# A change to a kernel

A Trainium2 kernel in raw Bass. Each change is traced through the code before it is run; then its result is given, and at the end why.

## The inputs

From the reference program:

~~~python
D_MODEL = 1024
BATCH = 1
SEQ = 256
DEPTH = 2
HEAD_DIM = 64
N_BRANCH = 4
BRANCH_WIDTH = D_MODEL // N_BRANCH
N_META = 16
BLOCK = 128
N_FRONT_PAD = BLOCK - N_META
SB_HEADS = BRANCH_WIDTH // HEAD_DIM
GLA_HEADS = BRANCH_WIDTH // HEAD_DIM
GLA_DK = HEAD_DIM // 2
GLA_DV = HEAD_DIM
GLA_LOW_RANK = 16
GLA_GATE_NORMALIZER = 16.0
ML_HEADS = BRANCH_WIDTH // HEAD_DIM
ML_DH = HEAD_DIM
CONV_WIDTH = 4
RET_HEADS = BRANCH_WIDTH // HEAD_DIM
RET_DH = HEAD_DIM
D_FF = -(-8 * D_MODEL // (3 * 256)) * 256
ROPE_BASE = 10000.0
NORM_EPS = 1e-6
IN_SPLIT_SIZES = (
    BRANCH_WIDTH, BRANCH_WIDTH, BRANCH_WIDTH,
    GLA_HEADS * GLA_DK, GLA_HEADS * GLA_DK, GLA_HEADS * GLA_DV,
    GLA_HEADS * GLA_DV, GLA_LOW_RANK,
    2 * BRANCH_WIDTH, BRANCH_WIDTH, ML_HEADS, ML_HEADS, BRANCH_WIDTH,
    BRANCH_WIDTH, BRANCH_WIDTH, BRANCH_WIDTH, BRANCH_WIDTH,
    N_BRANCH * D_MODEL,
)
IN_WIDTH = sum(IN_SPLIT_SIZES)
kernel_name = "hybrid_sb_gla_mlstm_retnet_block"
def setup_inputs(seed: int = 0) -> dict:
    key = jax.random.key(seed)
    ks = jax.random.split(key, 24)
    def nrm(k, shape, scale):
        return jax.random.normal(k, shape, F32) * scale
    def gain(k, shape):
        return 1.0 + 0.02 * jax.random.normal(k, shape, F32)
    return {
        'x': nrm(ks[0], (BATCH, SEQ, D_MODEL), 1.0),
        'meta_tokens': nrm(ks[1], (N_META, D_MODEL), 1.0),
        'norm_mix_pre': gain(ks[2], (DEPTH, D_MODEL)),
        'norm_mix_post': gain(ks[3], (DEPTH, D_MODEL)),
        'norm_ffn_pre': gain(ks[4], (DEPTH, D_MODEL)),
        'norm_ffn_post': gain(ks[5], (DEPTH, D_MODEL)),
        'w_in': nrm(ks[6], (DEPTH, D_MODEL, IN_WIDTH), D_MODEL ** -0.5),
        'gla_w_gate_up': nrm(ks[7], (DEPTH, GLA_LOW_RANK, GLA_HEADS * GLA_DK), GLA_LOW_RANK ** -0.5),
        'gla_b_gate': nrm(ks[8], (DEPTH, GLA_HEADS * GLA_DK), 0.1),
        'gla_norm': gain(ks[9], (DEPTH, GLA_HEADS * GLA_DV)),
        'ml_conv': nrm(ks[10], (DEPTH, CONV_WIDTH, 2 * BRANCH_WIDTH), CONV_WIDTH ** -0.5),
        'ml_b_i': nrm(ks[11], (DEPTH, ML_HEADS), 0.1),
        'ml_b_f': jnp.linspace(3.0, 6.0, ML_HEADS, dtype=F32)[None, :] + nrm(ks[12], (DEPTH, ML_HEADS), 0.1),
        'ml_norm': gain(ks[13], (DEPTH, BRANCH_WIDTH)),
        'ret_norm': gain(ks[14], (DEPTH, BRANCH_WIDTH)),
        'w_branch': nrm(ks[15], (DEPTH, N_BRANCH, BRANCH_WIDTH, D_MODEL), BRANCH_WIDTH ** -0.5),
        'b_merge': nrm(ks[16], (DEPTH, N_BRANCH, D_MODEL), 0.1),
        'w_out': nrm(ks[17], (DEPTH, D_MODEL, D_MODEL), D_MODEL ** -0.5),
        'ffn_w_gate': nrm(ks[18], (DEPTH, D_MODEL, D_FF), D_MODEL ** -0.5),
        'ffn_w_up': nrm(ks[19], (DEPTH, D_MODEL, D_FF), D_MODEL ** -0.5),
        'ffn_w_down': nrm(ks[20], (DEPTH, D_FF, D_MODEL), D_FF ** -0.5),
    }
def setup_inputs(seed=0):
    import zlib
    import numpy as np
    out = dict(_drawn_inputs(seed))
    spreads = {}
    factors = {'norm_ffn_post': 2.962,
     'gla_norm': 16.744,
     'ml_b_i': 64.0,
     'ml_norm': 18.404,
     'ret_norm': 18.164}
    for name, (base, spread) in spreads.items():
        noise = np.random.default_rng([zlib.crc32(name.encode()), seed]).standard_normal(out[name].shape)
        drawn = base * np.exp(spread * noise) if base else spread * noise
        out[name] = __import__('jax').numpy.asarray(drawn.astype(out[name].dtype))
    for name, factor in factors.items():
        out[name] = (out[name] * factor).astype(out[name].dtype)
    return out
~~~

## The kernel

This version passes the check below. Parts that the changes do not touch are left out, as marked.

~~~python
import itertools
from contextlib import ExitStack
import numpy as np
import concourse.bass as bass
from concourse import mybir
F32 = mybir.dt.float32
F32R = mybir.dt.float32r
ALU = mybir.AluOpType
ACT = mybir.ActivationFunctionType
ds = bass.ds
P = 128
D = 1024
KT = D // P
DEPTH = 2
META = 16
SEQ = 256
T = META + SEQ
HEADS = 4
HD = 64
DFF = 2816
FT = DFF // P
EPS = 1e-6
GLA_NORMALIZER = 16.0
NEG = -1e30
KB1, KB2 = META, META + P
SCW = 3 * P
# ... lines 27 to 30 left out
R_MIXPRE, R_MIXPOST, R_FFNPRE, R_FFNPOST, R_BGATE, R_GLAN, R_MLN, R_RETN, R_CONV, R_BMERGE = (
    0, 8, 16, 24, 32, 33, 35, 37, 39, 55)
NPAR = 87
# ... lines 34 to 38 left out
MIX_NO = {name: n for n, (name, _, _) in enumerate(MIX)}
TILES_OF = {"small": 1, "two": 2}
TURNS = ("mv", "gv", "rv", "sbv")
# ... lines 42 to 60 stand in the diff
    c["ident"][:] = np.eye(P)
    c["mean"][:] = 1.0 / D
    c["negtri"][:] = -(p[:, None] >= p[None, :]).astype(float)
    c["negones"][:] = -1
    c["eps"][:] = EPS
    r, head = p % 32, p // 32
# ... lines 67 to 70 left out
    q0 = np.arange(T)[None, :]
# ... lines 72 to 77 left out
    for h in range(HEADS):
        c["decay"][:, h * SCW:(h + 1) * SCW] = np.where(le, np.exp(log_gamma[h] * (q - p[:, None])), 0) / 8
    c["decay0"][:] = np.where(le0, np.exp(log_gamma[head][:, None] * (q0 - r[:, None])), 0) / 8
    half = HD // 2
    freq = (10000.0 ** (-np.arange(half, dtype=np.float32) / half)).astype(np.float32)
# ... lines 83 to 98 stand in the diff
           ("group", "gr"), ("load_tables", 1), ("conv", 0), ("group", "rg"), ("load_tables", 2), ("conv", 1), ("group", "gqk"),
           ("conv", 2), ("group", "rq"), ("conv", 3), ("group", "rk"), ("conv_silu",),
           ("group", "mv"), ("rot", 0), ("rot", 1),
# ... lines 102 to 135 left out
BEHIND = {
# ... lines 137 to 148 left out
    13: [("values", 2, 1), ("ret_scores0",), ("ret_scores", 0)],
    14: [("ret_scores", 1)],
# ... lines 151 to 162 stand in the diff
    29: [("branch", 3)],
    30: [("branch", 4)],
# ... lines 165 to 168 left out
def logit_place(j):
    pair, n = divmod(j // 2, 4)
# ... lines 171 to 175 left out
ROUND_AHEAD = 4
REST_AHEAD = 3
WARM_START, WARM_FIRST, WARM_NORM, WARM_PRE = 8, 4, 4, 3
RING, NORM_BANK = (0, 1, 2, 3), 5
# ... lines 180 to 184 left out
def plan_tiles():
    first, signal, place = [], [], []
# ... lines 187 to 205 left out
        turn = itertools.cycle(RING[:2])
# ... lines 207 to 238 left out
def build(nc, x, meta_tokens, norm_mix_pre, norm_mix_post, norm_ffn_pre, norm_ffn_post, w_in, gla_w_gate_up,
          gla_b_gate, gla_norm, ml_conv, ml_b_i, ml_b_f, ml_norm, ret_norm, w_branch, b_merge, w_out,
          ffn_w_gate, ffn_w_up, ffn_w_down, consts, out):
    TILE, SIGNAL, PLACE, TILE_OUT = plan_tiles()
    with ExitStack() as ctx:
        def sb(name, shape, dt=F32):
            return ctx.enter_context(nc.sbuf_tensor(name, shape, dt))
        def sem(name):
            return ctx.enter_context(nc.semaphore(name))
# ... lines 248 to 253 left out
        xh = sb("xh", [P, KT, T], F32R)
        xl = sb("xl", [P, KT, T], F32R)
        const = sb("const", [P, CONST_W])
        par = sb("par", [P, DEPTH, NPAR])
# ... lines 258 to 264 stand in the diff
        cut = {}
        at = 0
        for n, w in CONSTS:
            cut[n] = const[:, at:at + w]
            at += w
        def c3(name, n):
            return cut[name].rearrange("p (a b) -> p a b", a=n)
        def region(name, words):
            return ctx.enter_context(nc.sbuf_tensor(name, [P, words], F32))
# ... lines 274 to 299 left out
        M = dict(zip([n for n, _ in mix_spec], made))
        conv_at = b0 + sum(room(s) for _, s in mix_spec[:4])
        made, end = tenants(conv_at, [(n, s, F32) for n, s in gla_spec])
        M.update(zip([n for n, _ in gla_spec], made))
        assert end <= conv_at + 4 * 4 * (T + 3)
        (yh,), e1 = tenants(b0, [("yh", [P, 8, T], F32R)])
        (yl,), _ = tenants(e1, [("yl", [P, 8, T], F32R)])
# ... lines 307 to 314 left out
        (osq,), _ = tenants(b0, [("osq", [P, 6, T], F32)])
        (prows,), _ = tenants(b0, [("prows", [NPAR, DEPTH, P], F32)])
        (otok,), _ = tenants(b0, [("otok", [P, 2, D], F32)])
        banks = ctx.enter_context(nc.psum_tensor("banks", [P, 8, 512], F32))
        sc = [banks[:, 2 + i, :] for i in range(2)]
        ex, k0, e0, ops = (banks[:, 4 + i, :] for i in range(4))
        z_banks = [*sc, ex, e0]
        def meta_values(mix, pair):
# ... lines 323 to 332 stand in the diff
        branch_loaded = [sem(f"branch_loaded{i}") for i in range(2)]
        hi_ready, lo_ready = sem("hi_ready"), sem("lo_ready")
        half_used, tile_done = sem("half_used"), sem("tile_done")
        bank_free = [sem(f"bank_free{i}") for i in range(8)]
        first_loaded, const_loaded, par_loaded, par_late, meta_loaded, misc_set, bias_loaded = (
            sem(n) for n in ("first_loaded", "const_loaded", "par_loaded", "par_late", "meta_loaded", "misc_set", "bias_loaded"))
        x_loaded = [sem(f"x_loaded{i}") for i in range(2)]
        sq_ready = [[sem(f"sq_ready{n}_l{i}") for n in range(4)] for i in range(DEPTH)]
        out_rows, out_stored = sem("out_rows"), sem("out_stored")
        pair_done = sem("pair_done")
# ... lines 343 to 357 stand in the diff
         sb_keep, sb_p, ml_w, o_ready, o_free, den_dve, osq_ready,
         y_step, yh_ready, yl_ready, gates_ready, branch_free,
         half_ready, merge_step, mh_ready, ml_ready, ah_ready, al_ready, turn_ready, turn_free) = (per_layer(n) for n in names)
        G_MIX = [l * GROUPS for l in range(DEPTH)]
        G_LOGIT = [g + len(MIX) for g in G_MIX]
# ... lines 363 to 378 left out
        def bank_of(t):
            return banks[:, PLACE[t][0], :]
# ... lines 381 to 386 left out
        def wait_taken(eng, t, i=0, step=0):
            free, n, per = uses_of(t, step)
            eng.wait_ge(free, n + 1 + i * per)
        def group_tile(l, name):
            return TILE[l][("group", name)]
# ... lines 392 to 394 left out
                    parts[name](l, *which)
        def wait_h(eng, l, n, k):
# ... lines 397 to 402 stand in the diff
        PARAM_ROWS = [(r, src.rearrange("l (a p) -> a l p", p=P)) for r, src in (
            (R_MIXPRE, norm_mix_pre), (R_MIXPOST, norm_mix_post), (R_FFNPRE, norm_ffn_pre), (R_FFNPOST, norm_ffn_post),
# ... lines 405 to 412 left out
        def _(sp):
            def load(g, src, i=0, step=0, nk=KT):
                if g >= 2:
                    sp.wait_ge(hi_ready, 2 * (g - 1) + i * (2 * step))
                    sp.wait_ge(lo_ready, 2 * (g - 1) + i * (2 * step))
# ... lines 418 to 423 stand in the diff
                             x[0].rearrange("(b p) n -> p b n", p=P)[:, :, n * 512:n * 512 + 512]).then_inc(x_loaded[n], 16)
            load_rows(sp, PARAM_ROWS[4:7], par_loaded)
            for l in range(DEPTH):
                g = G_MIX[l]
                for name, c, kind in MIX:
                    if kind == "small":
                        load(g, cols(w_in[l], C_CODE, 32))
                        sp.dma_start(raw[g % 2][:, :, 32:64], cols(w_in[l], C_MI, 32)).then_inc(small_loaded, 16)
# ... lines 432 to 437 stand in the diff
                wo = w_out[l].rearrange("(k p) m -> p k m", p=P)
                wg = ffn_w_gate[l].rearrange("(k p) m -> p k m", p=P)
# ... lines 440 to 461 left out
            for n in range(4):
                half, b = n // 2, n % 2
# ... lines 464 to 468 left out
        def _(pe):
# ... lines 470 to 488 left out
            def features(t, g, c, mh, ml, q0, i=0, step=0):
                wh, wl = use_half(g, c, i, step)
                ps = open_tile(t, i, 2 * step)
                f = half_cols(g, c)
                for k in range(KT):
                    last = product(ps[:, 0:T - q0], wh[:, k, f], wl[:, k, f], mh[:, k, q0:], ml[:, k, q0:],
                                   k == 0, k == KT - 1)
                close_tile(last, t)
# ... lines 497 to 516 left out
            def mean_square(l, n, q0):
                t = TILE[l][f"norm{n}"]
                ps = open_tile(t)
                def tile(k):
                    pe.wait_ge(sq_ready[l][n], k + 1)
                    last = mm(ps[:, 0:T - q0], cut["mean"], sq[:, k, q0:], start=k == 0, stop=k == KT - 1)
# ... lines 523 to 533 left out
            def mean_square_first():
                t = TILE[0]["norm0"]
                ps = open_tile(t)
                pe.wait_ge(ss_ready, 10)
                mm(ps[:, 0:META], cut["mean"][0:META, :], sq[0:META, 0, 0:META], start=True, stop=True)
                for b, at in enumerate((KB1, KB2)):
                    for n in range(2):
                        last = mm(ps[:, at:at + P], cut["mean"], sq[:, 1 + 2 * b + n, 0:P], start=n == 0, stop=n == 1)
                close_tile(last, t)
            def first(l):
                g, t = G_MIX[l], group_tile(l, "small")
                assert MIX_NO["small"] == 0 and MIX_NO["mqk0"] == 1 and group_tile(l, "mqk0") == t + 1
                together([(t, g, 0), (t + 1, g + 1, 0), (t + 2, g + 1, 1)], in_step(FIRST_LAGS[l]), xh, xl, 0,
                         lambda k: pe.wait_ge(xh_ready[l], k + 1), lambda k: pe.wait_ge(xl_ready[l], k + 1))
# ... lines 548 to 554 stand in the diff
                    wait_taken(pe, group_tile(l, name) + j)
                if 0 < n < 3:
                    pe.wait_ge(turn_free[l], 2 * n)
                if n == 3:
                    pe.wait_ge(e0_free[l], 1)
                    wait_taken(pe, group_tile(l, "mqk0") + 1)
                ps, ps0 = turn_banks(name)
                for b, tok in enumerate((KB1, KB2)):
                    for j in range(2):
                        at = 256 * b + P * j
                        last = nc.tensor.transpose(ps[:, at:at + P], M["osb"][:, 2 * mix + j, tok:tok + P], cut["ident"])
                last.then_inc(turn_ready[l], 1)
                for j in range(2):
                    last = nc.tensor.transpose(ps0[0:META, P * j:P * j + P], M["osb"][:, 2 * mix + j, 0:META], cut["ident"])
                last.then_inc(turn_ready[l], 1)
            def gate(l):
                t = TILE[l][("gate",)]
# ... lines 572 to 586 stand in the diff
            def open_scores(l, mix, h):
                j = 4 * mix + h
# ... lines 589 to 595 left out
            def scores0(l, mix, qs, ks):
                d = open_scores0(l, mix)
                for h in range(HEADS):
                    i, rows = h // 2, head_rows[h]
                    last = mm(d[quad[h], 0:T], ks[rows, i, 0:32], qs[rows, i, :], start=True, stop=True)
                last.then_inc(k0_ready[l], 1)
            def scores(l, mix, i, qs, ks):
                dst = [open_scores(l, mix, 2 * i + h) for h in range(2)]
                for h in range(2):
                    mm(dst[h][:, 0:256], ks[head_rows[h], i, KB1:KB2], qs[head_rows[h], i, KB1:], start=True, stop=True)
                for h in range(2):
# ... lines 607 to 613 stand in the diff
                for h in (2 * i, 2 * i + 1):
# ... lines 615 to 620 stand in the diff
                    mm(k0[quad[h], 0:T], cut["negtri0"][quad[h], :], M["pt0"][quad[h], :], start=False, stop=False, skip_group_check=True)
                for h in heads:
                    mm(k0[quad[h], KB1:T], cut["negones"][:, 0:32], keep[:, h, 0:256], start=False, stop=False, skip_group_check=True)
# ... lines 624 to 631 left out
            def gla_scores0(l):
# ... lines 633 to 635 left out
                for h in range(HEADS):
                    mm(d[quad[h], 0:META], M["k00"][quad[h], :], M["q0"][quad[h], :], start=True, stop=True)
                    last = mm(d[quad[h], META:T], M["kr0"][quad[h], 0:32], M["qa"][quad[h], :], start=True, stop=True)
                last.then_inc(k0_ready[l], 1)
            def gla_scores(l, i):
                pe.wait_ge(ex_free[l], HEADS)
                dst = [open_scores(l, GLA, 2 * i + h) for h in range(2)]
                rows = [quad[2 * i + h] for h in range(2)]
# ... lines 644 to 649 left out
            def ml_exponent0(l):
                pe.wait_ge(ml_dve[l], 10)
                pe.wait_ge(e0_free[l], 1)
                for h in range(HEADS):
                    last = mm(e0[quad[h], 0:T], gl[:, 0:32], gr_rows[:, h, :], start=True, stop=True)
                last.then_inc(e0_ready[l], 1)
            def ml_exponent(l, h):
                pe.wait_ge(ex_free[l], HEADS + h)
                mm(ex[:, 0:256], gl[:, KB1:KB2], gr_rows[:, h, KB1:], start=True, stop=True)
                mm(ex[:, 256:SCW], gl[:, KB2:], gr_rows[:, h, KB2:], start=True, stop=True).then_inc(ex_ready[l], 1)
            def wait_p(l, mix, h):
                if mix == SB:
                    pe.wait_ge(sb_p0, l + 1)
                    pe.wait_ge(sb_p[l], h + 1)
                else:
                    pe.wait_ge(k0_free[l], mix + 1)
# ... lines 666 to 678 stand in the diff
                if n:
                    pe.wait_ge(o_free[l], n)
# ... lines 681 to 688 left out
                for h in heads:
                    last = mm(ops[head_rows[h], KB2:T], M["v"][:, 1, mix, h * HD:h * HD + HD], M["pt"][:, h, 256:SCW], start=False, stop=True)
# ... lines 691 to 701 left out
            def ret_scores0(l):
                pe.wait_ge(rot_done[l], 4)
                scores0(l, RET, M["rq"], M["rk"])
# ... lines 705 to 720 stand in the diff
                    pe.wait_ge(spread_free[l], 6)
                    pe.wait_ge(yh_ready[l], 8)
                    pe.wait_ge(yl_ready[l], 8)
                wh, wl = use_half(G_LOGIT[l] + at // 2, at % 2)
                c = at % 2 * P
                for pair in range(2):
# ... lines 727 to 729 left out
                    for n in (2 * pair, 2 * pair + 1):
                        for k in range(2):
                            last = product(branch_banks[j % 3][:, n % 2, 0:T - q0], wh[:, 2 * n + k, c:c + P], wl[:, 2 * n + k, c:c + P],
# ... lines 733 to 739 stand in the diff
                "ml_scores": lambda l, i: scores(l, ML, i, mq, mk), "ml_den": ml_den,
                "ret_scores0": ret_scores0, "ret_scores": lambda l, i: scores(l, RET, i, M["rq"], M["rk"]),
# ... lines 742 to 760 left out
            def down(l):
                q0, g, t = q_start(l), G_DOWN[l], TILE[l]["down"]
                with pe.Fori(0, 2) as i:
                    for j in range(6):
                        n = DOWN_K[j % 3]
                        for c in range(2):
                            wh, wl = use_half(g + j, c, i, 6)
                            tt = t + 2 * (j // 3) + c
# ... lines 769 to 788 left out
                nc.tensor.transpose(ps[:, 0:META], xt[0:META, 0, f], cut["ident"][0:META, 0:META])
                nc.tensor.transpose(ps[:, KB1:KB2], xt[:, 1, f], cut["ident"])
                close_tile(nc.tensor.transpose(ps[:, KB2:T], xt[:, 2, f], cut["ident"]), k)
# ... lines 792 to 795 left out
                close_tile(nc.tensor.transpose(open_tile(t)[:, 0:NPAR], prows[:, l, :], cut["ident"][0:NPAR, 0:NPAR]), t)
# ... lines 797 to 817 left out
                    last = nc.tensor.transpose(ps[:, c * P:c * P + P], hT[:, 4 * half + c, META + b * P:META + b * P + P], cut["ident"])
                close_tile(last, TILE_OUT + n)
        @block.scalar
        def _(act):
# ... lines 822 to 843 left out
            def taken(ins, t):
                ins.then_inc(bank_free[PLACE[t][0]], 1)
# ... lines 846 to 879 left out
            def first(l):
                t, half = group_tile(l, "small"), 2 * G_MIX[l] + ROUND_AHEAD
                wait_tile(act, t)
                taken(fn(M["small"][:], bank_of(t)[:, 0:T], ACT.Identity, bias=ifbias[:, l:l + 1]), t)
                round_half(half + 1)
                for j in range(2):
                    wait_tile(act, t + 1 + j)
# ... lines 887 to 909 stand in the diff
                    elif j:
                        round_half(half)
                        round_half(half + 1)
            def logit(l, j):
# ... lines 914 to 916 left out
                at = n * KT + m
                taken(fn(gates[:, at, q0:], bank_of(t)[:, 0:T - q0], ACT.Sigmoid if j >= SIGMOID_FROM else ACT.Identity,
                         bias=par[:, l, R_BMERGE + at:R_BMERGE + at + 1]), t)
                round_half(2 * G_LOGIT[l] + logit_half(j) + ROUND_AHEAD)
            def mo_sigmoid(l):
                for j in range(2):
                    wait_taken(act, group_tile(l, "mo") + j)
                fn(M["mo"][:], M["mo"][:], ACT.Sigmoid).then_inc(mo_ready, 1)
            def gate_sigmoid(l, n):
                q0, v = q_start(l), gates[:].rearrange("p (n m) t -> p n m t", n=4)
                for j in (8 + 2 * n, 8 + 2 * n + 1) if n < 4 else (18, 19):
                    wait_taken(act, TILE[l][("logit", j)])
                v = v[:, n, 0:4, q0:] if n < 4 else v[:, 0:2, 4:6, q0:]
                fn(v, v, ACT.Sigmoid).then_inc(gates_ready[l], 1)
            def gate(l):
# ... lines 932 to 951 left out
            def gla_exp_(l):
# ... lines 953 to 955 left out
                for dst, src, scale, bias in ((M["qa"], cum[:, KB1:], s, ref[:, 0:1]), (M["qb"], cum[:, KB2:], s, ref[:, 1:2]),
                                              (M["q0"], cum[:, 0:META], s, 0.0), (M["kr0"], cum[:, 0:KB2], -s, ref[:, 2:3]),
# ... lines 958 to 965 stand in the diff
            def sb_soft0(l):
                act.wait_ge(k0_ready[l], 1)
# ... lines 968 to 979 left out
            def ml_w0(l):
                act.wait_ge(e0_free[l], 2)
                fn(M["gwork2"][:], M["gwork"][:], ACT.Exp).then_inc(ml_w[l], 1)
            def ml_w_(l, h):
                act.wait_ge(ex_free[l], HEADS + h + 1)
                if h >= 2:
                    act.wait_ge(sc_free[l], 4 * ML + h - 1)
# ... lines 987 to 1000 stand in the diff
                fn(r, r, ACT.Exp, scale=-0.5).then_inc(hrstd_ready, 1)
            def round_y(l, n):
                fn(yh[:, n, :], M["osb"][:, n, :], ACT.Copy).then_inc(yh_ready[l], 1)
            def y_plain(l):
                for n in range(2):
                    act.wait_ge(o_free[l], n + 1)
                    round_y(l, n)
            def y_rest(l, p):
                act.wait_ge(y_step[l], p + 1)
# ... lines 1010 to 1113 left out
        def _(dve):
# ... lines 1115 to 1125 left out
            def taken(ins, t):
                ins.then_inc(bank_free[PLACE[t][0]], 1)
# ... lines 1128 to 1177 left out
            def first(l):
# ... lines 1179 to 1183 left out
            def group(l, name):
# ... lines 1185 to 1187 left out
            def turn(l, name):
                mix, n = V_OF[name], TURNS.index(name)
                ps, ps0 = turn_banks(name)
                dve.wait_ge(pad_set[l], 5)
                dve.wait_ge(turn_ready[l], 2 * n + 1)
                nc.vector.tensor_copy(M["v"][:, :, mix, :], ps.rearrange("p (b c) -> p b c", b=2)).then_inc(turn_free[l], 1)
                dve.wait_ge(turn_ready[l], 2 * n + 2)
                for h in range(HEADS):
                    ins = nc.vector.tensor_copy(meta_values(mix, h // 2)[quad_real[h], h % 2 * HD:h % 2 * HD + HD], ps0[0:META, h * HD:h * HD + HD])
                ins.then_inc(turn_free[l], 1)
            def logit(l, j):
                rest_of_half(2 * G_LOGIT[l] + logit_half(j) + REST_AHEAD)
# ... lines 1200 to 1211 stand in the diff
                if j == 0:
                    for name in ("mqk0", "mqk1"):
                        for c in range(2):
                            wait_taken(dve, group_tile(l, name) + c)
                    dve.wait_ge(pad_set[l], 3)
                for t in range(4):
                    tap = par[:, l, R_CONV + 4 * j + t:R_CONV + 4 * j + t + 1]
                    src = M["conv_in"][:, t, j:j + T]
# ... lines 1220 to 1236 left out
            def ml_rows(l):
                rows, small = M["rows"], M["small"]
# ... lines 1239 to 1243 left out
                nc.vector.tensor_copy(rows[32:36, 0, :], rows[64:68, 2, :]).then_inc(ml_dve[l], 1)
                dve.wait_ge(ml_dve[l], 3)
                tt(rows[32:36, 1, :], small[32:36, :], rows[32:36, 0, :], ALU.subtract).then_inc(ml_dve[l], 1)
                dve.wait_ge(ml_dve[l], 4)
                scan(rows[32:36, 2, :], rows[32:36, 1, :], rows[32:36, 1, :], 0.0, ALU.max, ALU.max).then_inc(ml_dve[l], 1)
                dve.wait_ge(ml_dve[l], 5)
                nc.vector.tensor_copy(gl[0:4, :], rows[32:36, 1, :]).then_inc(ml_dve[l], 1)
# ... lines 1251 to 1256 stand in the diff
                    dve.wait_ge(gla_exp[l], n + 1)
                    tt(dst[:], dst[:], src[:, c:c + dst.shape[1]], ALU.mult).then_inc(gla_ops[l], 1)
            def wait_spent(l, mix, pair):
                dve.wait_ge(o_ready[l], 2 * (mix - 1) + pair + 1)
            def sb_keep_head(l, h):
                dve.wait_ge(sb_soft[l], 3 * (h + 2))
                stt(M["pt"][:, h, :], z_banks[h][:, 0:SCW], 0.0, M["sb2"][:, h % 2, :], ALU.max, ALU.add).then_inc(sc_free[l], 1)
                dve.wait_ge(sc_free[l], h + 1)
                tt(M["pt"][:, h, :], M["pt"][:, h, :], cut["mask_lt"], ALU.mult).then_inc(sb_keep[l], 1)
            pt, pt0, sa = M["pt"], M["pt0"], M["sa"]
# ... lines 1267 to 1297 left out
            def ml_p0(l):
                dve.wait_ge(k0_ready[l], ML + 1)
                dve.wait_ge(ml_w[l], 1)
                wait_spent(l, ML, 1)
                stt(pt0[:], k0[:, 0:T], ML_SCALE, M["gwork2"][:], ALU.mult, ALU.mult).then_inc(k0_free[l], 1)
            def ml_p(l, h):
                j = 4 * ML + h
                dve.wait_ge(sc_ready[l], j + 1)
                dve.wait_ge(ml_w[l], h + 2)
                wait_spent(l, ML, h // 2)
# ... lines 1308 to 1316 stand in the diff
                tt(pt0[:], k0[:, 0:T], cut["decay0"], ALU.mult).then_inc(k0_free[l], 1)
            def ret_p(l, h):
# ... lines 1319 to 1321 left out
                tt(pt[:, h, :], sc[j % 2][:, 0:SCW], c3("decay", 4)[:, h, :], ALU.mult).then_inc(sc_free[l], 1)
            def head_var(l):
# ... lines 1324 to 1330 stand in the diff
            def y_plain(l):
                rest_of_y(l, 0, 0)
                rest_of_y(l, 1, 1)
            def y_rest(l, p):
# ... lines 1335 to 1341 stand in the diff
                    dve.wait_ge(mo_ready, l + 1)
                tt(osb[:, n, :], osb[:, n, :], M[gate][:, n % 2, :], ALU.mult).then_inc(y_step[l], 1)
                rest_of_y(l, p + 2, n)
            by_branch = gates[:].rearrange("p (n m) t -> p n m t", n=4)
            def rest_of_merged(l, m):
                q0 = q_start(l)
                dve.wait_ge(mh_ready[l], m + 1)
                tt(gathered_l[:, m, q0:], acc[:, m % 2, q0:], gathered_h[:, m, q0:].bitcast(F32), ALU.subtract).then_inc(ml_ready[l], 1)
            def branch(l, m):
                q0 = q_start(l)
                at = 2 * G_LOGIT[l] + branch_half(m)
# ... lines 1353 to 1418 left out
                for j in range(2 * NDOWN):
                    rest_of_half(2 * G_DOWN[l] + j + REST_AHEAD)
# ... lines 1421 to 1430 stand in the diff
                ts(gr_rows[0:4, h, :], ones[0:4, :], cut["ident"][0:4, h:h + 1], None, ALU.mult).then_inc(misc_set, 1)
            pads(0)
# ... lines 1433 to 1455 left out
        def _(pool):
            tt = nc.gpsimd.tensor_tensor
# ... lines 1458 to 1495 left out
~~~

## The check

Each version is built for the chip and then run in the instruction-level simulator with its race detector on. The run must end, and the outputs must be finite and agree with the reference within bounds. A version can fail by a data race, a semaphore race, a deadlock, NaN or inf, wrong values, a read of memory that it has not written, or a refusal by the build. The simulator fills memory that was never written with NaN and refuses most reads of bytes that still belong to an earlier tile. The race detector takes semaphore waits and drains, with what follows from them, as order. Queue order serves between TensorE's matmuls and transposes, except in the row-tile case below; on another engine it does not order a compute instruction's write after an earlier compute instruction's read, whatever the distance. It also counts as data races, when nothing orders them, two engines on one PSUM bank and 32-partition quadrant, reads included; two matmuls from different row tiles of one tiling mode into one bank and quadrant; and two Pool instructions in which different Q7 cores both read or both write the same 16 partitions, the cores being counted from each operand's start partition. A wait on an engine's compute instruction covers its earlier compute instructions. Most reads of SBUF or PSUM bytes last written under another tensor's name are refused, padding included.

## Change 1, to the kernel above

~~~diff
--- before.py
+++ after.py
@@ -42,19 +42,23 @@
 SB, GLA, ML, RET = range(4)
 NORM_ORDER = (4, 5, 2, 3, 6, 7)
 ML_SCALE = HD ** -0.5
+QUERY_ONLY = ("gr", "rg", "rq", "mo", "sbq")
+SWAP_BEHIND = {"rv": "rq", "sbq": "rk"}
 V_OF = {"sbv": SB, "gv": GLA, "mv": ML, "rv": RET}
 NLOGIT, NBRANCH, NOUT, NGU, NDOWN = 16, 4, 4, FT, 12
 ALONE = 26
 MERGING = NLOGIT + NBRANCH
 GROUPS = len(MIX) + NLOGIT + NBRANCH + NOUT + NGU + NDOWN
 DOWN_K = (8, 8, 6)
-CONSTS = [("ident", 128), ("mean", 128), ("eps", 1), ("negtri", 128), ("negones", 128), ("perm", 128), ("negtri0", 32),
+CONSTS = [("ident", 128), ("mean", 128), ("eps", 1), ("negtri", 128), ("negones", 128), ("negtri0", 32),
           ("mask_lt", SCW), ("neg_lt", SCW), ("neg_le", SCW), ("mask_le", SCW),
           ("mask_lt0", T), ("neg_lt0", T), ("neg_le0", T), ("mask_le0", T),
           ("decay", 4 * SCW), ("decay0", T), ("cos", T), ("sin", T),
-          ("headsum", 6 * 12), ("headbc", 6 * P), ("denind", 16), ("denind0", 4), ("negind", 4)]
+          ("headsum", 3 * 32), ("headbc", 6 * P), ("denind", 32), ("negind", 4)]
 CONST_FIRST = 257
 CONST_W = sum(w for _, w in CONSTS)
+def head_row(pair, i):
+    return 32 * (2 * pair + i) if pair < 2 else 32 * (pair - 2) + 1 + i
 def constants():
     c = {n: np.zeros((P, w), np.float64) for n, w in CONSTS}
     p = np.arange(P)
@@ -83,16 +87,13 @@
     ang = (np.arange(T, dtype=np.float32)[None, :] * freq[:, None]).astype(np.float32).astype(np.float64)
     c["cos"][:] = np.tile(np.cos(ang), (4, 1))
     c["sin"][:] = np.tile(np.concatenate([-np.sin(ang), np.sin(ang)]), (2, 1))
-    other = np.where(p % HD < half, p + half, p - half)
-    c["perm"][other, p] = 1
+    c["headsum"][:HD, 0] = c["headsum"][HD:, 32] = 1.0 / HD
+    c["headsum"][:HD, 64 + 1] = c["headsum"][HD:, 64 + 2] = 1.0 / HD
     for pair in range(6):
         for i in range(P):
-            j = 2 * pair + i // HD
-            c["headsum"][i, pair * 12 + j] = 1.0 / HD
-            c["headbc"][j, pair * P + i] = 1
+            c["headbc"][head_row(pair, i // HD), pair * P + i] = 1
+    c["denind"][:, 0] = 1
     for h in range(HEADS):
-        c["denind"][:, h * 4 + h] = 1
-        c["denind0"][:, h] = head == h
         c["negind"][32 + h, h] = -1
     return np.concatenate([c[n] for n, _ in CONSTS], axis=1).astype(np.float32)
 PROJECT = [("first",), ("group", "mqk1"), ("gate",), ("load_tables", 0), ("silu_tables",),
@@ -151,12 +152,7 @@
     15: [("values", 3, 0)],
     16: [("values", 3, 1)],
     17: [("headsum",)],
-    19: [("headbc", 0)],
-    20: [("headbc", 1)],
-    21: [("headbc", 2)],
-    22: [("headbc", 3)],
-    23: [("headbc", 4)],
-    24: [("headbc", 5)],
+    19: [("headbc",)],
     26: [("branch", 0)],
     27: [("branch", 1)],
     28: [("branch", 2)],
@@ -258,7 +254,7 @@
         ifbias = sb("ifbias", [P, DEPTH])
         wgate = sb("wgate", [P, DEPTH, P])
         glaref = sb("glaref", [P, 4])
-        dm2 = sb("dm2", [12, T])
+        dm2 = sb("dm2", [P, T])
         ones = sb("ones", [P, T])
         gl = sb("gl", [P, T])
         gr_rows = sb("gr_rows", [P, HEADS, T])
@@ -323,10 +319,11 @@
             if pair == 0:
                 return M["v0"][:, mix, :]
             return M["v0b" if mix in (SB, RET) else "v0c"][:, mix // 3 if mix in (SB, RET) else mix - GLA, :]
+        def turned_of(name):
+            return M["sa"] if name == "rq" else M["sb2"]
         def turn_banks(name):
             return (ops, k0) if name == "sbv" else (sc[0], sc[1])
-        rot_banks = [ex, e0]
-        spread_banks = sc
+        spread_banks = [banks[:, 2 + p, :] for p in range(6)]
         branch_banks = [banks[:, 2 + 2 * i:4 + 2 * i, :] for i in range(3)]
         raw_loaded = [sem(f"raw_loaded{i}") for i in range(2)]
         small_loaded = sem("small_loaded")
@@ -343,15 +340,16 @@
         ss_ready = sem("ss_ready")
         mo_ready, den_abs, hrstd_ready, hlog_ready, sb_p0, sb_keep0, den_ready, ml_em = (
             sem(n) for n in ("mo_ready", "den_abs", "hrstd_ready", "hlog_ready", "sb_p0", "sb_keep0", "den_ready", "ml_em"))
+        em_spread, swapped = sem("em_spread"), sem("swapped")
         names = """
-            rot_ready rot_free spread_ready spread_free sq_summed
+            rot_sin spread_ready spread_free sq_summed
             silu_ready silu_scaled rstd_ready xn_ready xh_ready xl_ready post_scaled h_ready pad_set
             rot_cos rot_done conv_step conv_done gla_soft gla_dve gla_exp gla_ops ml_soft ml_dve
             sc_ready sc_free ex_ready ex_free k0_ready k0_free e0_ready e0_free sb_soft sb_keep
             sb_p ml_w o_ready o_free den_dve osq_ready
             y_step yh_ready yl_ready gates_ready branch_free half_ready merge_step mh_ready
             ml_ready ah_ready al_ready turn_ready turn_free""".split()
-        (rot_ready, rot_free, spread_ready, spread_free,
+        (rot_sin, spread_ready, spread_free,
          sq_summed, silu_ready, silu_scaled, rstd_ready, xn_ready, xh_ready, xl_ready, post_scaled, h_ready,
          pad_set, rot_cos, rot_done, conv_step, conv_done, gla_soft, gla_dve, gla_exp, gla_ops, ml_soft,
          ml_dve, sc_ready, sc_free, ex_ready, ex_free, k0_ready, k0_free, e0_ready, e0_free, sb_soft,
@@ -397,6 +395,8 @@
             eng.wait_ge(h_ready[l], n // 2 * KT + k + 1)
         def q_start(l):
             return META if l == DEPTH - 1 else 0
+        def group_start(l, name):
+            return q_start(l) if name in QUERY_ONLY else 0
         head_rows = [slice(HD * (h % 2), HD * (h % 2) + HD) for h in range(HEADS)]
         quad = [slice(32 * h, 32 * h + 32) for h in range(HEADS)]
         quad_real = [slice(32 * h, 32 * h + META) for h in range(HEADS)]
@@ -418,6 +418,12 @@
                 sp.dma_start(raw[g % 2][:, 0:nk, 0:src.shape[2]], src).then_inc(raw_loaded[g % 2], 16)
             def cols(w, c, n=256):
                 return w.rearrange("(k p) n -> p k n", p=P)[:, :, c:c + n]
+            def swap(l, name):
+                for j in range(2):
+                    wait_taken(sp, group_tile(l, name) + j)
+                for at in range(0, P, HD):
+                    for to, src in ((at, at + 32), (at + 32, at)):
+                        sp.dma_start(turned_of(name)[to:to + 32, :, 0:T], M[name][src:src + 32, :, :]).then_inc(swapped, 16)
             sp.dma_start(xt[0:META, 0, :], meta_tokens).then_inc(meta_loaded, 16)
             for n in range(2):
                 sp.dma_start(xt[:, 1:3, n * 512:n * 512 + 512],
@@ -432,6 +438,8 @@
                         sp.dma_start(raw[g % 2][:, :, 64:128], cols(w_in[l], C_MF, 64)).then_inc(small_loaded, 16)
                     else:
                         load(g, cols(w_in[l], c))
+                    if name in SWAP_BEHIND:
+                        swap(l, SWAP_BEHIND[name])
                     g += 1
                 wm = w_in[l].rearrange("(k p) n -> p k n", p=P)
                 wb = w_branch[l].rearrange("n (k p) m -> p (n k) m", p=P)
@@ -548,7 +556,7 @@
             def group(l, name):
                 g, t = G_MIX[l] + MIX_NO[name], group_tile(l, name)
                 for j in range(2):
-                    features(t + j, g, j, xh, xl, 0)
+                    features(t + j, g, j, xh, xl, group_start(l, name))
             def turn(l, name):
                 mix, n = V_OF[name], TURNS.index(name)
                 for j in range(2):
@@ -572,15 +580,6 @@
                 wait_taken(pe, group_tile(l, "small"))
                 pe.wait_ge(bias_loaded, 48)
                 close_tile(mm(open_tile(t)[:, 0:T], wgate[:, l, :], M["small"][:], start=True, stop=True), t)
-            def rot(l, i):
-                name = ("rq", "rk")[i // 2]
-                pe.wait_ge(const_loaded, 48)
-                wait_taken(pe, group_tile(l, name) + i % 2)
-                if i == 0:
-                    wait_taken(pe, group_tile(l, "mqk1"))
-                if i >= 2:
-                    pe.wait_ge(rot_free[l], i - 1)
-                mm(rot_banks[i % 2][:, 0:T], cut["perm"], M[name][:, i % 2, :], start=True, stop=True).then_inc(rot_ready[l], 1)
             def logit(l, j):
                 n = logit_half(j)
                 features(TILE[l][("logit", j)], G_LOGIT[l] + n // 2, n % 2, xh, xl, q_start(l))
@@ -607,7 +606,7 @@
                     mm(dst[h][:, 256:SCW], ks[head_rows[h], i, KB2:], qs[head_rows[h], i, KB2:], start=True, stop=True).then_inc(sc_ready[l], 1)
             def sb_scores(l, i):
                 qs, ks = M["sbq"], M["sbk"]
-                pe.wait_ge(rot_free[l], 4)
+                pe.wait_ge(rot_done[l], 4)
                 pe.wait_ge(turn_free[l], 6)
                 for h in (2 * i, 2 * i + 1):
                     mm(z_banks[h][:, 0:256], ks[head_rows[h], i, KB1:KB2], qs[head_rows[h], i, KB1:], start=True, stop=False)
@@ -615,6 +614,7 @@
                     mm(z_banks[h][:, 256:SCW], ks[head_rows[h], i, KB2:], qs[head_rows[h], i, KB2:], start=False, stop=True).then_inc(sc_ready[l], 1)
             def sb_exponent(l, i):
                 keep, heads = M["pt"], (2 * i, 2 * i + 1)
+                pe.wait_ge(const_loaded, 48)
                 pe.wait_ge(sb_keep0, l + 1)
                 pe.wait_ge(sb_keep[l], 2 * i + 2)
                 for h in heads:
@@ -666,13 +666,14 @@
                     pe.wait_ge(sc_free[l], 4 * mix + h + 1)
             def ml_den(l):
                 pe.wait_ge(e0_free[l], 2)
-                den = c3("denind", 4)
-                wait_p(l, ML, 0)
-                mm(e0[0:4, 0:T], cut["denind0"], M["pt0"][:], start=True, stop=False)
                 for h in range(HEADS):
                     wait_p(l, ML, h)
-                    mm(e0[0:4, KB1:T], den[:, h, :], M["pt"][:, h, 0:256], start=False, stop=False)
-                    last = mm(e0[0:4, KB2:T], den[:, h, :], M["pt"][:, h, 256:SCW], start=False, stop=h == 3)
+                for h in range(HEADS):
+                    mm(e0[quad[h], 0:T], cut["denind"][quad[h], :], M["pt0"][quad[h], :], start=True, stop=False)
+                for h in range(HEADS):
+                    mm(e0[quad[h], KB1:T], cut["denind"], M["pt"][:, h, 0:256], start=False, stop=False)
+                for h in range(HEADS):
+                    last = mm(e0[quad[h], KB2:T], cut["denind"], M["pt"][:, h, 256:SCW], start=False, stop=True)
                 last.then_inc(den_ready, 1)
             def values(l, mix, pair):
                 n = 2 * mix + pair
@@ -705,16 +706,23 @@
             def headsum(l):
                 t = TILE[l][("headsum",)]
                 ps = open_tile(t)
-                for p in range(6):
-                    pe.wait_ge(osq_ready[l], 6)
-                    last = mm(ps[0:12, 0:T], c3("headsum", 6)[:, p, :], osq[:, p, :], start=p == 0, stop=p == 5)
+                total = c3("headsum", 3)
+                pe.wait_ge(osq_ready[l], 6)
+                for g in range(HEADS):
+                    mm(ps[quad[g], 0:T], total[:, g % 2, :], osq[:, g // 2, :], start=True, stop=False)
+                for g in range(HEADS):
+                    last = mm(ps[quad[g], 0:T], total[:, 2, :], osq[:, 2 + g, :], start=False, stop=True)
                 close_tile(last, t)
-            def headbc(l, p):
+            def headbc(l):
                 pe.wait_ge(hrstd_ready, l + 1)
                 pe.wait_ge(sc_free[l], 4 * HEADS)
-                if p >= 2:
-                    pe.wait_ge(spread_free[l], p - 1)
-                mm(spread_banks[p % 2][:, 0:T], c3("headbc", 6)[:, p, :], M["rows"][:, 0, :], start=True, stop=True).then_inc(spread_ready[l], 1)
+                pe.wait_ge(ex_free[l], 2 * HEADS)
+                pe.wait_ge(k0_free[l], 4)
+                pe.wait_ge(den_abs, l + 1)
+                pe.wait_ge(o_free[l], 8)
+                for p in range(6):
+                    rows = slice(HD * p, HD * p + HD) if p < 2 else quad[p - 2]
+                    mm(spread_banks[p][:, 0:T], c3("headbc", 6)[rows, p, :], M["rows"][rows, 0, :], start=True, stop=True).then_inc(spread_ready[l], 1)
             def branch(l, m):
                 q0, at = q_start(l), branch_half(m)
                 if m == 0:
@@ -733,7 +741,7 @@
                                            yh[:, 2 * n + k, q0:], yl[:, 2 * n + k, q0:], k == 0, k == 1)
                     last.then_inc(half_used if pair else pair_done, 1)
             parts = {
-                "first": first, "group": group, "turn": turn, "gate": gate, "rot": rot, "logit": logit, "headsum": headsum, "headbc": headbc,
+                "first": first, "group": group, "turn": turn, "gate": gate, "logit": logit, "headsum": headsum, "headbc": headbc,
                 "sb_scores0": sb_scores0, "sb_scores": sb_scores,
                 "sb_exponent": sb_exponent, "gla_scores0": gla_scores0, "gla_scores": gla_scores,
                 "ml_exponent0": ml_exponent0, "ml_exponent": ml_exponent, "ml_scores0": ml_scores0,
@@ -887,23 +895,23 @@
                     taken(fn(M["conv_in"][:, j, 3:], bank_of(t + 1 + j)[:, 0:T], ACT.Copy), t + 1 + j)
                     round_half(half + 2 + j)
             def group(l, name):
-                t = group_tile(l, name)
+                t, q0 = group_tile(l, name), group_start(l, name)
                 half = 2 * (G_MIX[l] + MIX_NO[name]) + ROUND_AHEAD
                 for j in range(2):
                     wait_tile(act, t + j)
-                    ps = bank_of(t + j)[:, 0:T]
+                    ps = bank_of(t + j)[:, 0:T - q0]
                     if name == "mqk1":
                         ins = fn(M["conv_in"][:, 3 - j, 3:], ps, ACT.Copy)
                     elif name == "gqk":
                         ins = fn((M["gq"], M["gk"])[j][:], ps, ACT.Copy, scale=(HD // 2) ** -0.5 if j == 0 else 1.0)
                     elif name in ("gr", "rg"):
-                        ins = fn(M[name][:, j, :], ps, ACT.Silu)
+                        ins = fn(M[name][:, j, q0:], ps, ACT.Silu)
                     elif name == "sbq":
-                        ins = fn(M["sbq"][:, j, :], ps, ACT.Copy, scale=HD ** -0.5)
+                        ins = fn(M["sbq"][:, j, q0:], ps, ACT.Copy, scale=HD ** -0.5)
                     elif name in V_OF:
                         ins = fn(M["osb"][:, 2 * V_OF[name] + j, :], ps, ACT.Copy)
                     else:
-                        ins = fn(M[name][:, j, :], ps, ACT.Copy)
+                        ins = fn(M[name][:, j, q0:], ps, ACT.Copy)
                     taken(ins, t + j)
                     if name != "mqk1":
                         round_half(half + j)
@@ -958,8 +966,12 @@
                                               (M["kr1"], cum[:, KB1:], -s, ref[:, 3:4]), (M["k00"], cum[:, 0:32], -s, 0.0)):
                     fn(dst[:], src, ACT.Exp, scale=scale, bias=bias).then_inc(gla_exp[l], 1)
             def ml_em_(l):
-                act.wait_ge(ml_dve[l], 11)
-                fn(M["rows"][0:4, 1, :], M["rows"][32:36, 0, :], ACT.Exp, scale=-1.0).then_inc(ml_em, 1)
+                rows = M["rows"]
+                act.wait_ge(ml_dve[l], 12)
+                fn(rows[32:36, 0, :], rows[32:36, 0, :], ACT.Exp, scale=-1.0).then_inc(ml_em, 1)
+                act.wait_ge(ml_em, l + 1)
+                for h in range(HEADS):
+                    act.dma_start(rows[32 * h:32 * h + 1, 1, :], rows[32 + h:33 + h, 0, :]).then_inc(em_spread, 16)
             def take_out(l, n):
                 act.wait_ge(o_ready[l], n + 1)
                 fn(M["osb"][:, n, :], ops[:, 0:T], ACT.Copy).then_inc(o_free[l], 1)
@@ -987,14 +999,14 @@
                 fn(M["sb2"][:, h % 2, :], M["sa"][:, h % 2, :], ACT.Exp).then_inc(ml_w[l], 1)
             def den_abs_(l):
                 act.wait_ge(den_ready, l + 1)
-                act.wait_ge(ml_em, l + 1)
-                fn(M["rows"][0:4, 0, :], e0[0:4, 0:T], ACT.Abs).then_inc(den_abs, 1)
+                act.wait_ge(em_spread, 64 * (l + 1))
+                fn(M["rows"][:, 0, :], e0[:, 0:T], ACT.Abs).then_inc(den_abs, 1)
             def head_square(l, p):
                 n = NORM_ORDER[p]
                 act.wait_ge(o_free[l], n + 1)
                 fn(osq[:, p, :], M["osb"][:, n, :], ACT.Square).then_inc(osq_ready[l], 1)
             def head_rstd(l):
-                r = M["rows"][0:12, 0, :]
+                r = M["rows"][:, 0, :]
                 wait_taken(act, TILE[l][("headsum",)])
                 fn(r, r, ACT.Ln).then_inc(hlog_ready, 1)
                 act.wait_ge(hlog_ready, l + 1)
@@ -1200,12 +1212,12 @@
             def rot(l, i):
                 name = ("rq", "rk")[i // 2]
                 v = M[name][:, i % 2, :]
-                turned = M["sa"][:, i % 2, 0:T]
+                turned = turned_of(name)[:, i % 2, 0:T]
                 dve.wait_ge(const_loaded, 48)
-                dve.wait_ge(rot_ready[l], i + 1)
-                tt(turned, rot_banks[i % 2][:, 0:T], cut["sin"], ALU.mult).then_inc(rot_free[l], 1)
+                dve.wait_ge(swapped, 64 * (2 * l + i // 2 + 1))
+                tt(turned, turned, cut["sin"], ALU.mult).then_inc(rot_sin[l], 1)
                 tt(v, v, cut["cos"], ALU.mult).then_inc(rot_cos[l], 1)
-                dve.wait_ge(rot_free[l], i + 1)
+                dve.wait_ge(rot_sin[l], i + 1)
                 dve.wait_ge(rot_cos[l], i + 1)
                 tt(v, v, turned, ALU.add).then_inc(rot_done[l], 1)
             def conv(l, j):
@@ -1251,6 +1263,7 @@
                 for h in range(HEADS):
                     ts(gr_rows[32:36, h, :], rows[32:36, 2, :], cut["negind"][32:36, h:h + 1], None, ALU.mult).then_inc(ml_dve[l], 1)
                 tt(rows[32:36, 0, :], rows[32:36, 0, :], rows[32:36, 2, :], ALU.add).then_inc(ml_dve[l], 1)
+                nc.vector.memset(rows[:, 1, :], 1.0).then_inc(ml_dve[l], 1)
             def gla_decay(l):
                 for n, (dst, src, c) in enumerate(((M["qa"], M["gq"], KB1), (M["qb"], M["gq"], KB2), (M["q0"], M["gq"], 0),
                                                    (M["kr0"], M["gk"], 0), (M["kr1"], M["gk"], KB1), (M["k00"], M["gk"], 0))):
@@ -1308,9 +1321,9 @@
                 stt(pt[:, h, :], sc[j % 2][:, 0:SCW], ML_SCALE, M["sb2"][:, h % 2, :], ALU.mult, ALU.mult).then_inc(sc_free[l], 1)
             def den_square(l):
                 dve.wait_ge(den_abs, l + 1)
-                tt(M["rows"][0:4, 2, :], M["rows"][0:4, 0, :], M["rows"][0:4, 1, :], ALU.max).then_inc(den_dve[l], 1)
+                tt(M["rows"][:, 2, :], M["rows"][:, 0, :], M["rows"][:, 1, :], ALU.max).then_inc(den_dve[l], 1)
                 dve.wait_ge(den_dve[l], 1)
-                tt(dm2[0:4, :], M["rows"][0:4, 2, :], M["rows"][0:4, 2, :], ALU.mult).then_inc(den_dve[l], 1)
+                tt(dm2[:], M["rows"][:, 2, :], M["rows"][:, 2, :], ALU.mult).then_inc(den_dve[l], 1)
             def ret_p0(l):
                 wait_spent(l, RET, 1)
                 dve.wait_ge(k0_ready[l], RET + 1)
@@ -1324,7 +1337,7 @@
                 t = TILE[l][("headsum",)]
                 wait_tile(dve, t)
                 dve.wait_ge(den_dve[l], 2)
-                taken(stt(M["rows"][0:12, 0, :], dm2[:], EPS, bank_of(t)[0:12, 0:T], ALU.mult, ALU.add), t)
+                taken(stt(M["rows"][:, 0, :], dm2[:], EPS, bank_of(t)[:, 0:T], ALU.mult, ALU.add), t)
             def rest_of_y(l, i, n):
                 dve.wait_ge(yh_ready[l], i + 1)
                 tt(yl[:, n, :], M["osb"][:, n, :], yh[:, n, :].bitcast(F32), ALU.subtract).then_inc(yl_ready[l], 1)
@@ -1335,7 +1348,7 @@
                 osb, n = M["osb"], NORM_ORDER[p]
                 row, gate = {GLA: (R_GLAN, "gr"), ML: (R_MLN, "mo"), RET: (R_RETN, "rg")}[n // 2]
                 dve.wait_ge(spread_ready[l], p + 1)
-                stt(osb[:, n, :], osb[:, n, :], par[:, l, row + n % 2:row + n % 2 + 1], spread_banks[p % 2][:, 0:T],
+                stt(osb[:, n, :], osb[:, n, :], par[:, l, row + n % 2:row + n % 2 + 1], spread_banks[p][:, 0:T],
                     ALU.mult, ALU.mult).then_inc(spread_free[l], 1)
                 dve.wait_ge(spread_free[l], p + 1)
                 if gate == "mo":
@@ -1421,10 +1434,9 @@
             nc.vector.memset(ifbias[:], 0.0).then_inc(misc_set, 1)
             nc.vector.memset(ones[:], 1.0).then_inc(misc_set, 1)
             nc.vector.memset(wgate[:], 0.0).then_inc(misc_set, 1)
-            nc.vector.memset(dm2[:], 1.0).then_inc(misc_set, 1)
             nc.vector.memset(gl[:], 0.0).then_inc(misc_set, 1)
             nc.vector.memset(gr_rows[:], 0.0).then_inc(misc_set, 1)
-            dve.wait_ge(misc_set, 6)
+            dve.wait_ge(misc_set, 5)
             nc.vector.memset(gl[32:36, :], 1.0).then_inc(misc_set, 1)
             dve.wait_ge(first_loaded, 16)
             for h in range(HEADS):
~~~

### Trace

1. The hunks in order.
   - Constants: `perm` goes, `headsum` and `denind` change shape, `headbc` changes its rows, `denind0` goes, `head_row`, `QUERY_ONLY` and `SWAP_BEHIND` arrive.
   - `BEHIND[19]` holds one `headbc`.
   - `dm2` grows from 12 to 128 partitions.
   - `spread_banks` becomes banks 2 to 7, and `rot_banks` goes.
   - Semaphores `em_spread`, `swapped` and `rot_sin` arrive.
   - SP gains `swap`, four DMAs into `sa` or `sb2`.
   - PE: `group` starts at `group_start`, `rot` is removed, and `sb_scores`, `sb_exponent`, `ml_den`, `headsum` and `headbc` change.
   - ACT: `group` writes from `q0`, `ml_em_` is in place plus four DMAs, and `den_abs_` and `head_rstd` take all partitions.
   - DVE: `rot` reads the swapped copy, `ml_rows` gains a memset of `rows[:, 1, :]`, `den_square` and `head_var` widen, `y_rest` reads `spread_banks[p]`, and the `dm2` memset goes.

2. Constants. `head_row(0,0)=0`, `(0,1)=32`, `(1,0)=64`, `(1,1)=96`, `(2,0)=1`, `(2,1)=2`, `(5,0)=97`, `(5,1)=98`. `headsum` slice 0 feeds column 0 from partitions 0 to 63, slice 1 from 64 to 127, and slice 2 feeds columns 1 and 2. For g=0: total 0 on osq 0. For g=1: total 1 on osq 0, landing in row 32. For g=2: osq 1, row 64. The second loop puts osq 2+g in rows 32g+1 and 32g+2. These match `head_row`. The `headbc` slices are 0:64, 64:128, then the quads, each holding its two rows. The layout agrees.

3. `ml_den`. Each K=32 matmul writes `e0[quad[h], 0:T]` with start, from row tile h into quadrant h, so no two row tiles share a quadrant. The K=128 matmuls then add to the same columns. The Trainium skill's PSUM page says `first_mm` clears a bank by the quadrants written, so four starts in four quadrants do not clear one another. Row 32h gets the sum and the other rows get 0. `Abs` then gives 0 there, and the max with `rows[:, 1, :]`, meant to be 1, gives 1. That is finite.

4. `headbc` over banks 2 to 7. `sc_free >= 16` covers 2 and 3, `ex_free >= 8` covers 4, `k0_free >= 4` covers 5, `den_abs` covers 6 and `o_free >= 8` covers 7. The six outputs lie in six different banks, so their row tiles do not meet.

5. `em_spread`: four DMAs of 16 give 64, and `den_abs_` waits for `64 * (l + 1)`, the whole total. `act.wait_ge(ml_em, l + 1)` orders the exp before the DMAs. The Exp waits `ml_dve >= 12`. Counts: the gl copy must be number 6, four `ts` bring 10, the `tt` 11, the memset 12. The former wait of 11 confirms the count.

6. The new memset and its neighbours. The sequence on DVE is: `dve.wait_ge(ml_dve[l], 4)`, the scan reading `rows[32:36, 1, :]` (increment 5), `dve.wait_ge(ml_dve[l], 5)`, `nc.vector.tensor_copy(gl[0:4, :], rows[32:36, 1, :])` (increment 6), the four `ts` into `gr_rows` reading `rows[32:36, 2, :]` (7 to 10), the `tt` on `rows[32:36, 0, :]` (11), then `memset(rows[:, 1, :], 1.0)` (12). The line numbers leave no gap: the copy is line 1250 and the `for h` is line 1251. Does anything order the memset after the copy's read? The memset covers partitions 32 to 35 of slice 1, exactly the copy's source, 272 columns. The last wait before it is for 5, which covers the scan and not the copy. Waiting for 6 would be needed to cover that read, and no such wait stands there. The check states that queue order on an engine other than TensorE does not order a write after an earlier read, whatever the distance. The pair is therefore unordered in layer 0 on every schedule.

7. Is the pair rescued by other means? The five instructions in between carry increments but no waits, and no drain is printed between lines 1250 and 1253. Increments alone do not hold DVE back. The scan's own read is covered by the wait for 5, so the race is with the gl copy alone.

8. `swapped`. Four DMAs of 16 make 64 for `rq`, and the next four serve `rk`. `rot` waits `64 * (2 * l + i // 2 + 1)`: 64, 64, 128, 128. Could `rk`'s increments help meet 64? SP puts no wait on `swapped` between the two swaps, so separation rests on the load waits on `lo_ready` and on the order in `MIX`, which is left out. The doubt stays open. The DMA page warns that two DMAs in flight on one semaphore can fill each other's count.

9. Query-only groups in layer 1. ACT writes `M["rq"][:, j, 16:]`, while `swap` reads `M[name][src:src + 32, :, :]`, `rot` reads all of `v`, and `scores0` reads `qs[rows, i, :]`. No changed line writes columns 0 to 15 in layer 1. `yh`, `osq` and `otok` are tenants at `b0`, the base also used for the mix tiles. If `rq` lies under `yh`, those 16 columns carry another name's bytes and the read would be refused. The start of `mix_spec` is left out, so this is possible rather than shown, and it falls later, in layer 1.

10. `misc_set`: ifbias, ones, wgate, gl and gr_rows give 5, which agrees with the new wait of 5. Any waits on later totals in other engines' left-out lines cannot be judged.

11. Weighing. The memset of `rows[:, 1, :]` against the unwaited read by the gl copy is printed in full, certain and in layer 0. The stale 16 columns and the shared `swapped` semaphore depend on hidden lines. The forecast is a data race on `rows[32:36, 1, :]`.

Verdict before the run: it fails with a data race (chance of passing: 4 in 100).

### Result

The version failed with a semaphore race.

~~~text
SemaphoreRace: DVE (I-8665) waits for semaphore $147 swapped >= 64, which can be met by SP (I-140) (incremented it to 16), SP (I-141) (incremented it to 32), SP (I-142) (incremented it to 48), SP (I-143) (incremented it to 64) and also by SP (I-143) (incremented it to 64), SP (I-149) (incremented it to 80), SP (I-150) (incremented it to 96), SP (I-151) (incremented it to 112): on hardware the wait may pass after either.
~~~

## Trying a fix

Step 8 left this open: I-140 to I-143 fill semaphore $147 to 64, but I-149 to I-151 can help. A wait before `rk`'s DMAs, using no further semaphore, orders their increments later. The patch also mends step 6's race and step 9's unwritten columns, likely a fault.

~~~diff
--- before.py
+++ after.py
@@ -422,4 +422,6 @@
                 for j in range(2):
                     wait_taken(sp, group_tile(l, name) + j)
+                if name == "rk":
+                    sp.wait_ge(swapped, 64 * (2 * l + 1))
                 for at in range(0, P, HD):
                     for to, src in ((at, at + 32), (at + 32, at)):
@@ -901,4 +903,6 @@
                     wait_tile(act, t + j)
                     ps = bank_of(t + j)[:, 0:T - q0]
+                    if q0:
+                        fn(M[name][:, j, 0:q0], ps[:, 0:q0], ACT.Copy)
                     if name == "mqk1":
                         ins = fn(M["conv_in"][:, 3 - j, 3:], ps, ACT.Copy)
@@ -1264,4 +1268,5 @@
                     ts(gr_rows[32:36, h, :], rows[32:36, 2, :], cut["negind"][32:36, h:h + 1], None, ALU.mult).then_inc(ml_dve[l], 1)
                 tt(rows[32:36, 0, :], rows[32:36, 0, :], rows[32:36, 2, :], ALU.add).then_inc(ml_dve[l], 1)
+                dve.wait_ge(ml_dve[l], 11)
                 nc.vector.memset(rows[:, 1, :], 1.0).then_inc(ml_dve[l], 1)
             def gla_decay(l):
~~~

Increments of the `rk` swap now follow all four they could replace; layer 1's follow through `wait_taken`. The `rq` DMAs need nothing from `rk`, so no deadlock is expected. Waiting for 11 covers the copy's read and leaves the total at 12. The layer 1 copy fills 16 discarded query columns with finite values of the right tensor. Remaining risks are earlier uses of `sa` and `sb2` in left-out lines, and widened row tiles. Chance of passing: 66 in 100.

The patched version passed the check.

The pass confirms the patch as a whole; it was not run on a chip. It cures the fault, but SP now holds `rk`'s copies and the loads queued behind them until `rq`'s copies have landed. The wait for 11 is more than the `gl` copy's 6 needs. No run tested the memset wait or the column fill alone, and the fill is a guess at left-out lines.

## Why change 1 failed

The deciding rule comes from the message (one wait, different increments). The Trainium skill's DMA page backs it: DMAs sharing a semaphore can fill each other's count, and completion is not FIFO per issuing engine.

A chip could be harmed: DVE may multiply bytes of `sa` that have not landed. The earlier kernel made the swapped copy on PE, with a `perm` matmul counted by `rot_ready`, so no DMA count was involved.

The trace in hindsight. Step 8 had the place and dropped it. It asked whether `rk`'s increments could help meet 64, cited the right warning, then wrote "The doubt stays open" and tied it to the left-out order in `MIX`. Step 11 ranked it as resting on hidden lines. The printed `PROJECT` order, with the `rk` and `mv` groups ahead of `("rot", 0)`, shows that taking the `rk` tiles does not need the rotation. Whether the loads' waits on `hi_ready` and `lo_ready` hold the `rk` swap back until that rotation rests on left-out lines; the message settles that they do not. Step 8 also omitted `wait_taken(sp, ...)`, which waits for ACT's taking, not for the rotation.

Step 6's race follows from the stated checker rule, but no report shows it: it was not run alone. The patched version lacks it, through `dve.wait_ge(ml_dve[l], 11)`. Calling it certain did not make it the reported fault.

Step 9's unwritten columns were only possible. The patched version writes them in layer 1 for every name in `QUERY_ONLY`; whether they would have failed was not run.

To carry over. When two batches of DMAs share one semaphore and a wait counts only the first batch, look for an order that holds the second batch's increments back until that wait has passed or the first batch's increments have all arrived; issue order on the same queue does not supply it.
